# A change to a kernel

A Trainium2 kernel in raw Bass. Each change is traced through the code before it is run; then its result is given, and at the end why.

## The inputs

From the reference program:

~~~python
D_MODEL = 2048
BATCH = 1
SEQ = 256
DEPTH = 2
DEC_BATCH = 8
DEC_SEQ = 8
PAST_LEN = 2048
PAGE_SIZE = 128
N_META = 16
N_EVEN = (DEPTH + 1) // 2
N_ODD = DEPTH // 2
D_A = D_MODEL // 2
H_A = 8
BS_A = D_A // H_A
CONV_A = 4
C_RG = 8.0
D_B = D_MODEL // 2
H_B = 8
DK_B = D_B // H_B
DV_B = D_B // H_B
CHUNK_B = 64
LB_FLOOR = 1e-30
D_C = D_MODEL // 2
GROUP_C = 16
G_C = D_C // GROUP_C
P_C = 64
D_FF = ((8 * D_MODEL // 3 + 127) // 128) * 128
CONV_F = 3
EPS = 1e-6
EVEN_SPLITS = (D_A, D_A, D_B, D_B, D_B, D_B)
EVEN_SPLIT_IDX = tuple(int(v) for v in np.cumsum(EVEN_SPLITS)[:-1])
kernel_name = "hybrid_rglru_hgrn2_s5_convffn_step"
F32 = jnp.float32
~~~

The reference program's inputs, by name, type and shape:

~~~text
x_prompt: float32 [1, 256, 2048]
x_sample: float32 [8, 8, 2048]
state_a_conv: float32 [1, 8, 3, 1024]
state_a_h: float32 [1, 8, 1024]
state_b_S: float32 [1, 8, 8, 128, 128]
state_c_re: float32 [1, 8, 64, 64]
state_c_im: float32 [1, 8, 64, 64]
state_ffn_conv: float32 [2, 8, 2, 5504]
meta_tokens: float32 [16, 2048]
g_mix: float32 [2, 2048]
w_in_e: float32 [1, 2048, 6144]
conv_a_w: float32 [1, 4, 1024]
conv_a_b: float32 [1, 1024]
w_ra: float32 [1, 8, 128, 128]
b_ra: float32 [1, 8, 128]
w_ia: float32 [1, 8, 128, 128]
b_ia: float32 [1, 8, 128]
lam_a: float32 [1, 1024]
lb_logits: float32 [1, 1024]
gn_b: float32 [1, 1024]
w_out_e: float32 [1, 2048, 2048]
w_in_c: float32 [1, 2048, 1024]
lam_re: float32 [1, 64, 64]
lam_im: float32 [1, 64, 64]
log_dt: float32 [1, 64]
bmat_re: float32 [1, 64, 64, 16]
bmat_im: float32 [1, 64, 64, 16]
cmat_re: float32 [1, 64, 16, 64]
cmat_im: float32 [1, 64, 16, 64]
d_skip: float32 [1, 1024]
w_glu_v: float32 [1, 1024, 2048]
w_glu_g: float32 [1, 1024, 2048]
g_ffn: float32 [2, 2048]
w_up: float32 [2, 2048, 5504]
w_gate: float32 [2, 2048, 5504]
conv_f_w: float32 [2, 3, 5504]
conv_f_b: float32 [2, 5504]
w_down: float32 [2, 5504, 2048]
g_final: float32 [2048]
~~~

## The kernel

This version passes the check below. Parts that the changes do not touch are left out, as marked.

~~~python
import numpy as np
import concourse.bass as bass
from concourse import mybir
from contextlib import ExitStack
F32 = mybir.dt.float32
F32R = mybir.dt.float32r
ALU = mybir.AluOpType
ACT = mybir.ActivationFunctionType
ds = bass.ds
P = 128
D = 2048
DC = D // P
META, SEQ = 16, 256
TP = META + SEQ
NS, LS = 8, 8
T = TP + NS * LS
DA = D // 2
HEADS = DA // P
FFC = 43
DFF = FFC * P
EPS = 1e-6
C_RG = 8.0
RING = 4
TILE_K = 8
TW = TILE_K * P
PARTS = [(0, 15), (15, 14), (29, 14)]
G5, C5, P5 = 64, 16, 64
PAIRS = G5 // 2
CH = 16
NCH = T // CH
PCH = TP // CH
UNITS = PCH + NS
POOL_HEAD, DVE_HEAD, ROW_TURNS = 16, 33, 6
CREDIT = 4
BANK_CREDIT = 3
COL = {}
# ... lines 37 to 43 left out
PCOLS = _n
class Steps:
    def __init__(self, eng, sem):
        self.eng, self.sem, self.base, self.k, self.i, self.per = eng, sem, 0, 0, None, 0
    def then(self, ins):
        ins.then_inc(self.sem, 1)
        self.k += 1
        if self.i is None:
            self.eng.wait_ge(self.sem, self.base + self.k)
        else:
            self.eng.wait_ge(self.sem, self.i * self.per + (self.base + self.k))
    def enter(self, i, per):
        self.base += self.k
        self.k, self.i, self.per = 0, i, per
    def leave(self, turns):
        assert self.k == self.per, (self.k, self.per)
        self.base += turns * self.per
        self.k, self.i = 0, None
class Phase:
    def __init__(self, name, bodies, tiles, groups, banks, tile0, group0):
        self.name, self.bodies, self.tiles, self.groups, self.banks = name, bodies, tiles, groups, banks
        self.tile0, self.group0 = tile0, group0
    def tile(self, i, j):
        return i * self.tiles + (self.tile0 + j)
    def slot_use(self, i, j):
        return i * (self.tiles // RING) + ((self.tile0 + j) // RING + 1)
    def group(self, i, r):
        return i * self.groups + (self.group0 + r)
    def bank(self, r):
        return r % self.banks
def plan():
    out, t, g = {}, 0, 0
    rows = [("head", HEADS, 12, 6, 3), ("wout", 8, 4, 2, 2)]
    ffn = lambda l: [x for p, (_, n) in enumerate(PARTS)
                     for x in ((f"up{l}{p}", n, 4, 2, 2), (f"down{l}{p}", 8, 4, 2, 2))]
    rows += ffn(0) + [("win", 4, 4, 2, 2), ("glu", 8, 4, 4, 4)] + ffn(1)
    for name, b, ti, gr, banks in rows:
        out[name] = Phase(name, b, ti, gr, banks, t, g)
        t += b * ti
        g += b * gr
    return out, t
def halves(n):
    return [(0, (n + 1) // 2), ((n + 1) // 2, n // 2)]
def conv_row_parts(total, own):
    out = []
    for q in range(-(-total // P)):
        a, b = q * P, min(total, (q + 1) * P)
        if a < own:
            out.append((q, 0, min(b, own) - a, "p", a))
        if b > own:
            lo = max(a, own)
            out.append((q, lo - a, b - lo, "s", lo - own))
    return out
STORES_A = len(conv_row_parts(216, 24)) + 2
STORES_F = len(conv_row_parts(774, 86))
STORES_C = 4
def build(nc, a, o):
    PH, _ = plan()
    ctx = ExitStack()
    with ctx:
        def sb(name, shape, dt=F32):
            return ctx.enter_context(nc.sbuf_tensor(name, shape, dt))
        def sem(name):
            return ctx.enter_context(nc.semaphore(name))
        X = sb("X", [P, DC, T])
# ... lines 109 to 112 left out
        ident = sb("ident", [P, P])
# ... lines 114 to 120 left out
        tiny = sb("tiny", [P, 12, HEADS])
        rate, lbm, oml = tiny[:, 0, :], tiny[:, 1, :], tiny[:, 2, :]
        arena = nc.sbuf_base
        arena += -arena % 32
        def place(name, shape, at, dt=F32):
            t = nc.alloc_sbuf_tensor_at(name, shape, dt, offset=arena + at)
            size = 4 * int(np.prod(shape[1:]))
            assert arena + at + size <= nc.sbuf_usable_end, (name, arena + at + size - nc.sbuf_usable_end)
            return t, at + size + (-size % 32)
        act, at_h = place("act", [P, 16, 2, T], 0, F32R)
        h, at_u = place("h", [P, DC, 2, T], at_h, F32R)
        def union(at, *items):
            out = []
            for name, shape in items:
                t, at = place(name, shape, at)
                out.append(t)
            return out
# ... lines 138 to 145 left out
        XC, RT = union(14 * slot_bytes, ("XC", [P, T]), ("RT", [P, T]))
        GG, = union(15 * slot_bytes, ("GG", [P, 2, T]))
        UPW = 2 + TP + NS * (2 + LS)
        UP, CV, GT, AC, SF, NCF, srow, orow = union(
            at_u, ("UP", [P, UPW]), ("CV", [P, UPW]), ("GT", [P, T]), ("AC", [P, T]),
            ("SF", [P, NS * 2, FFC]), ("NCF", [P, 1 + NS, 2, FFC]), ("srow", [P, 6, P]), ("orow", [P, 7, P]))
        xs, _ = place("xs", [P, 2, PAIRS, T], 0)
        U5, CTm, BTm, A5, st5, ys5, tmp5, io5o = union(
            at_u, ("U5", [P, 8, T]), ("CTm", [P, 8, 2, P]), ("BTm", [P, 8, 2, P]), ("A5", [P, 2, 2, PAIRS]),
            ("st5", [P, NS, 2, PAIRS]), ("ys5", [P, 2, T]), ("tmp5", [P, 2, 2 * PAIRS * NS]), ("io5o", [2 * PAIRS, 9, P]))
        r5, CN, CX, Bn, BX, B2, io5, zz = union(
            0, ("r5", [PAIRS, 16, P]), ("CN", [P, 2, 8, P5]), ("CX", [P, 2, 8, P]), ("Bn", [P, 2, PAIRS, C5]),
            ("BX", [P, 2, 8, P]), ("B2", [P, 2, PAIRS, C5]), ("io5", [2 * PAIRS, NS, P]), ("zz", [P, 4, PAIRS]))
        GS, VT = union(at_u, ("GS", [P, T]), ("VT", [P, T]))
        yg, yo = union(at_u, ("yg", [P, 2, T]), ("yo", [P, 3, D]))
        bank = [ctx.enter_context(nc.psum_tensor(f"bank{i}", [P, 512], F32)) for i in range(8)]
        BA = (bank[3], bank[4])
        BM = (bank[5], bank[6])
        BO = bank[7]
        landed = [sem(f"landed{s}") for s in range(RING)]
        rounded = sem("rounded")
        split = sem("split")
        used = sem("used")
        evac = sem("evac")
        h_hi, h_lo = sem("h_hi"), sem("h_lo")
        act_hi, act_lo = sem("act_hi"), sem("act_lo")
# ... lines 172 to 188 left out
        u_ready, s_done, inter = sem("u_ready"), sem("s_done"), sem("inter")
        sbg, oo, oms, oinv, osq, ob = sem("sbg"), sem("oo"), sem("oms"), sem("oinv"), sem("osq"), sem("ob")
        wr_in, ss_in, s_out = sem("wr_in"), sem("ss_in"), sem("s_out")
        up_in, cv0, cv2, gelu, prod = sem("up_in"), sem("cv0"), sem("cv2"), sem("gelu"), sem("prod")
        sf_in, sf_t, sf_c = sem("sf_in"), sem("sf_t"), sem("sf_c")
        nc_t, nc_c, nc_v = sem("nc_t"), sem("nc_c"), sem("nc_v")
        in5, a5v, a5a, t5, c5, x5, x5a, x5v = (sem(n) for n in ("in5", "a5v", "a5a", "t5", "c5", "x5", "x5a", "x5v"))
        scan5, fs_t, fs_c, y5, y5v, y5g = (sem(n) for n in ("scan5", "fs_t", "fs_c", "y5", "y5v", "y5g"))
        gsig = sem("gsig")
        yg_done, y_t, y_c = sem("yg_done"), sem("y_t"), sem("y_c")
        block = ctx.enter_context(nc.Block())
        def one(t, c):
            return t[:, ds(c, 1), :].rearrange("p a t -> p (a t)")
        def part(t, c, r):
            return t[:, ds(c, 1), r, :].rearrange("p a t -> p (a t)")
        def col(name, k=0):
            return prm[:, COL[name] + k:COL[name] + k + 1]
        def dcol(name, i, k=0):
            return prm[:, ds(i + (COL[name] + k), 1)]
        def padded(t, start, pitch):
            return t[:, start:start + NS * pitch].rearrange("p (s w) -> p s w", w=pitch)
        def samples(t):
            return t[:, TP:T].rearrange("p (s w) -> p s w", w=LS)
        def bands(t, d):
            return t[:, 0:T].rearrange("p (c w) -> p c w", w=CH)[:, :, d:CH]
        XAs, CTs = padded(XA, 3 + TP, 3 + LS), padded(CT, 3 + TP, 3 + LS)
        UPs, CVs = padded(UP, 2 + TP, 2 + LS), padded(CV, 2 + TP, 2 + LS)
        NORMS = {"head": 0, "up00": 1, "win": 2, "up10": 3, "final": 4}
        @block.sync
        def _(e):
            flat = lambda x: x.rearrange("(c p) -> c p", p=P)
            rowsets = [
                [(a["g_mix"].rearrange("l (c p) -> (l c) p", p=P), 32), (a["g_ffn"].rearrange("l (c p) -> (l c) p", p=P), 32),
                 (flat(a["g_final"]), 16)],
                *[[(a["conv_f_w"].rearrange("l k (c p) -> (l k c) p", p=P)[86 * q:86 * q + 86], 86)] for q in range(3)],
                [(a["conv_f_b"].rearrange("l (c p) -> (l c) p", p=P), 86)],
                [(a["conv_a_w"][0].rearrange("k (c p) -> (k c) p", p=P), 32), (flat(a["conv_a_b"][0]), 8),
                 (a["b_ra"][0], 8), (a["b_ia"][0], 8), (flat(a["lam_a"][0]), 8), (flat(a["lb_logits"][0]), 8),
                 (flat(a["gn_b"][0]), 8), (flat(a["d_skip"][0]), 8)],
                [(a["state_a_h"][0].rearrange("s (c p) -> (s c) p", p=P), 64)],
                *[[(a["state_a_conv"][0].rearrange("s r (c p) -> (s r c) p", p=P)[96 * q:96 * q + 96], 96)] for q in range(2)],
            ]
            e.dma_start(ident[:], a["c_ident"]).then_inc(consts_in, 16)
            e.dma_start(masks[:], a["c_masks"]).then_inc(consts_in, 16)
            xp, xsm = a["x_prompt"][0], a["x_sample"].rearrange("s t d -> (s t) d")
            for dst, src in ((xin[0:META, 0, :], a["meta_tokens"]), (xin[META:P, 0, :], xp[0:P - META]),
                             (xin[:, 1, :], xp[P - META:2 * P - META]), (xin[0:META, 2, :], xp[2 * P - META:SEQ]),
                             (xin[META:META + NS * LS, 2, :], xsm)):
                e.dma_start(dst, src).then_inc(x_in, 16)
            for q, sets in enumerate(rowsets):
                r = 0
                for src, n in sets:
                    e.dma_start(rows[r:r + n, q, :], src).then_inc(rows_in, 16)
                    r += n
            def load(ph, i, j, w, k0, kn, c):
                e.wait_ge(split, ph.tile(i, j) + 1)
                e.dma_start(raw[:, j % RING, 0:kn * P].rearrange("p (k n) -> p k n", k=kn),
                            w[k0 * P:(k0 + kn) * P, ds(c, P)].rearrange("(k p) n -> p k n", p=P)) \
                    .then_inc(landed[j % RING], 16)
            ph = PH["head"]
            columns = [2 * DA, 3 * DA, 4 * DA, 0, 5 * DA, DA]
            with e.Fori(0, HEADS) as i:
                for j in range(12):
                    load(ph, i, j, a["w_in_e"][0], 8 * (j % 2), 8, (i + 1) * P + (columns[j // 2] - P))
            with e.Fori(0, 8) as i:
                for j in range(4):
                    load(PH["wout"], i, j, a["w_out_e"][0], 8 * (j % 2), 8, i * (2 * P) + (j // 2) * P)
            def ffn(l):
                for p, (f0, n) in enumerate(PARTS):
                    with e.Fori(0, n) as i:
                        for j in range(4):
                            load(PH[f"up{l}{p}"], i, j, a["w_up" if j < 2 else "w_gate"][l], 8 * (j % 2), 8, i * P + f0 * P)
                    with e.Fori(0, 8) as i:
                        for j in range(4):
                            k0, kn = halves(n)[j % 2]
                            load(PH[f"down{l}{p}"], i, j, a["w_down"][l], f0 + k0, kn, i * (2 * P) + (j // 2) * P)
            ffn(0)
            with e.Fori(0, 4) as i:
                for j in range(4):
                    load(PH["win"], i, j, a["w_in_c"][0], 8 * (j % 2), 8, i * (2 * P) + (j // 2) * P)
            with e.Fori(0, 8) as i:
                for j in range(4):
                    load(PH["glu"], i, j, a["w_glu_v" if j % 2 == 0 else "w_glu_g"][0], 0, 8, i * (2 * P) + (j // 2) * P)
            ffn(1)
        @block.scalar
        def _(e):
            sc = nc.scalar
            def round_tile(ph, i, j):
                e.wait_ge(landed[j % RING], (ph.slot_use(i, j) + 1) * 16)
                e.wait_ge(used, ph.tile(i, j) + 1 + RING)
                sc.activation(wh[:, j % RING, :], raw[:, j % RING, :], ACT.Copy).then_inc(rounded, 1)
            def hi_of_x(ph, i, r, g, c):
                e.wait_ge(evac, ph.group(i, r) + 1 + BANK_CREDIT)
                sc.activation(part(h, c, 0), one(X, c), ACT.Copy, scale=prm[:, ds(c + g, 1)]).then_inc(h_hi, 1)
            def norm_root(n):
                e.wait_ge(ms_inv, n + 1)
                sc.activation(rs[:], rs[:], ACT.Sqrt).then_inc(rstd, 1)
# ... lines 286 to 352 left out
            def store_rows(src, parts, dst_p, dst_s):
                for q, r0, n, whose, to in parts:
                    dst = dst_p if whose == "p" else dst_s
                    e.dma_start(dst[to:to + n], src[r0:r0 + n, q, :]).then_inc(out_dma, 16)
# ... lines 357 to 365 left out
            def ffn(l, gnext):
# ... lines 367 to 371 left out
                for p, (f0, n) in enumerate(PARTS):
                    ph = PH[f"up{l}{p}"]
                    cc = l * FFC + f0
                    with e.Fori(0, n) as i:
                        for j in range(4):
# ... lines 377 to 382 left out
                            if j == 2:
                                e.wait_ge(cv2, i + (cc + 1))
                                sc.activation(CV[:, 0:UPW - 2], CV[:, 0:UPW - 2], ACT.Gelu_apprx_tanh).then_inc(gelu, 1)
                            if j == 3:
                                e.wait_ge(prod, i + (cc + 1))
                                sc.activation(part(act, i, 0), AC[:], ACT.Copy).then_inc(act_hi, 1)
                    ph = PH[f"down{l}{p}"]
                    last = p == len(PARTS) - 1
                    with e.Fori(0, ph.bodies - (last and l == 1)) as i:
                        for j in range(4):
                            round_tile(ph, i, j)
                            if last and gnext is not None and j % 2:
                                hi_of_x(ph, i, j // 2, gnext, i * 2 + j // 2)
                e.wait_ge(out_dma, 16 * (STORES_A if l == 0 else STORES_A + STORES_F + STORES_C))
                for q in range(7):
                    w = min(P, 774 - q * P)
                    e.wait_ge(nc_t, 3 + l * 7 + q + 1)
                    sc.activation(orow[0:w, q, :], BM[q % 2][0:w, 0:P], ACT.Copy).then_inc(nc_c, 1)
                e.wait_ge(nc_c, 3 + l * 7 + 7)
                store_rows(orow, conv_row_parts(774, 86), o["p_f_conv"][l].rearrange("s r (c p) -> (s r c) p", p=P),
                           o["s_f_conv"][l].rearrange("s r (c p) -> (s r c) p", p=P))
            ffn(0, COL["g_mix"] + DC)
            norm_root(NORMS["win"])
            e.wait_ge(a5v, 1)
            sc.activation(r5[:, 3, 0:2], r5[:, 2, 0:2], ACT.Exp).then_inc(a5a, 1)
            e.wait_ge(a5v, 2)
            sc.activation(r5[:, 6, :], r5[:, 5, :], ACT.Exp).then_inc(a5a, 1)
            e.wait_ge(a5v, 3)
            sc.activation(r5[:, 10, :], r5[:, 9, :], ACT.Sin)
            sc.activation(r5[:, 11, :], r5[:, 9, :], ACT.Sin, scale=0.5).then_inc(a5a, 1)
            ph = PH["win"]
            with e.Fori(0, ph.bodies) as i:
                for j in range(4):
                    round_tile(ph, i, j)
            for k in range(PAIRS):
                e.wait_ge(x5, 2 * k + 1)
                sc.activation(xs[:, 0, k, :], (BA if k % 2 == 0 else BM)[0][:, 0:T], ACT.Copy).then_inc(x5a, 1)
            for s in range(9):
                e.wait_ge(fs_t, s + 1)
                sc.activation(io5o[:, s, :], BM[s % 2][0:2 * PAIRS, 0:P], ACT.Copy).then_inc(fs_c, 1)
            e.wait_ge(fs_c, 9)
            for r, (np_, ns_) in enumerate((("p_c_re", "s_c_re"), ("p_c_im", "s_c_im"))):
                e.dma_start(o[np_][0, 0].rearrange("(q g) p -> q (g p)", g=2), io5o[32 * r:32 * r + 32, 0, :]).then_inc(out_dma, 16)
                e.dma_start(o[ns_][0].rearrange("s (q g) p -> q s (g p)", g=2), io5o[32 * r:32 * r + 32, 1:9, :]).then_inc(out_dma, 16)
            for c in range(8):
                e.wait_ge(y5v, c + 1)
                sc.activation(ys5[:, c % 2], ys5[:, c % 2], ACT.Gelu_apprx_tanh).then_inc(y5g, 1)
                e.wait_ge(y5g, c + 1)
                sc.activation(act[:, c, 0, :], ys5[:, c % 2], ACT.Copy).then_inc(act_hi, 1)
            ph = PH["glu"]
            with e.Fori(0, ph.bodies) as i:
                for j in range(4):
                    round_tile(ph, i, j)
                    if j % 2:
                        e.wait_ge(used, ph.tile(i, j) + 1 + CREDIT)
                        sc.activation(GS[:], bank[j][:, 0:T], ACT.Sigmoid).then_inc(gsig, 1)
                        hi_of_x(ph, i, j, COL["g_ffn"] + DC, i * 2 + j // 2)
            ffn(1, None)
            norm_root(NORMS["final"])
            e.wait_ge(out_dma, 16 * (STORES_A + 2 * STORES_F + STORES_C))
            for c in range(DC):
                e.wait_ge(y_t, c + 1)
                sc.activation(yo[:, 0:2, c * P:(c + 1) * P], bank[c % 2][:, 0:256].rearrange("p (a n) -> p a n", a=2), ACT.Copy)
                sc.activation(yo[0:64, 2, c * P:(c + 1) * P], bank[c % 2][0:64, 256:384], ACT.Copy).then_inc(y_c, 1)
                if c % 4 == 3:
                    c0, c1 = (c - 3) * P, (c + 1) * P
# ... lines 449 to 455 left out
        def _(e):
            gp = nc.gpsimd
            st = Steps(e, pchain)
            def square(xc, first):
                if first:
                    gp.tensor_tensor(ssq[:], xc, xc, ALU.mult).then_inc(ssq_added, 1)
                else:
                    st.then(gp.tensor_tensor(sq[:], xc, xc, ALU.mult))
                    gp.tensor_tensor(ssq[:], ssq[:], sq[:], ALU.add).then_inc(ssq_added, 1)
            for c in range(DC):
                e.wait_ge(x_c, c + 1)
# ... lines 467 to 470 left out
            with e.Fori(0, HEADS) as i:
# ... lines 472 to 501 left out
                e.wait_ge(mu, n)
                gp.tensor_tensor(IG[:, 1:T], IG[:, 1:T], RT[:, 1:T], ALU.mult).then_inc(b_ready, 1)
                st.leave(HEADS)
            def squares(ph, groups, norm):
                e.wait_ge(ms_done, norm)
                st.then(gp.memset(ssq[:], 0.0))
                with e.Fori(0, ph.bodies) as i:
                    st.enter(i, 2)
                    for r in range(2):
                        e.wait_ge(evac, ph.group(i, groups[r]) + 1 + BANK_CREDIT)
                        e.wait_ge(ssq_added, i * 2 + (norm * DC + r))
                        square(one(X, i * 2 + r), False)
                    st.leave(ph.bodies)
            def load_past(l):
                src = a["state_ffn_conv"][l].rearrange("s r (c p) -> (s r c) p", p=P)
                for q in range(6):
                    w = min(P, 688 - q * P)
                    e.dma_start(srow[0:w, q, :], src[q * P:q * P + w]).then_inc(sf_in, 16)
# ... lines 520 to 528 left out
            for r, n in enumerate(("bmat_re", "bmat_im")):
                e.dma_start(Bn[:, r], a[n][0].rearrange("(q g) p c -> (g p) q c", g=2)).then_inc(in5, 16)
            for r, n in enumerate(("cmat_re", "cmat_im")):
                e.dma_start(CN[:, r], a[n][0].rearrange("(j g) c p -> (g c) j p", g=8)).then_inc(in5, 16)
            for r, n in enumerate(("state_c_re", "state_c_im")):
                e.dma_start(io5[32 * r:32 * r + 32], a[n][0].rearrange("s (q g) p -> q s (g p)", g=2)).then_inc(in5, 16)
            e.wait_ge(y5v, 8)
            e.wait_ge(out_dma, 16 * (STORES_A + STORES_F + STORES_C))
            load_past(1)
            squares(PH["glu"], (1, 3), 3)
            squares(PH["down12"], (0, 1), 4)
        @block.vector
        def _(e):
            v = nc.vector
            st = Steps(e, dchain)
            def split_tile(ph, i, j):
                e.wait_ge(rounded, ph.tile(i, j) + 1 + RING)
                v.tensor_tensor(wl[:, j % RING, :], raw[:, j % RING, :], wh[:, j % RING, :].bitcast(F32), ALU.subtract) \
                    .then_inc(split, 1)
            def multiplied(ph, i, j):
                e.wait_ge(used, ph.tile(i, j) + 1 + CREDIT)
            def lo_of_x(c, g, hn):
                e.wait_ge(h_hi, hn)
                hi = part(h, c, 0).bitcast(F32)
                v.scalar_tensor_tensor(out=part(h, c, 1), in0=one(X, c), scalar=prm[:, ds(c + g, 1)], in1=hi,
                                       op0=ALU.mult, op1=ALU.subtract).then_inc(h_lo, 1)
            def norm_inverse(n):
                e.wait_ge(ms_done, n + 1)
                st.then(v.tensor_scalar(rs[:], BO[:, 0:T], 1.0 / D, EPS, ALU.mult, ALU.add))
                v.reciprocal(rs[:], rs[:]).then_inc(ms_inv, 1)
                e.wait_ge(rstd, n + 1)
# ... lines 560 to 566 left out
            for c in range(DC):
                e.wait_ge(x_t, c + 1)
                v.tensor_copy(X[:, c, :], bank[c % 2][:, 0:T]).then_inc(x_c, 1)
            e.wait_ge(rows_t, 9)
            e.wait_ge(x_t, DC)
# ... lines 572 to 618 left out
                def take(dst, r):
                    multiplied(ph, i, 2 * r + 1)
                    v.tensor_tensor(dst, bank[ph.bank(r)][:, 0:T], rs[:], ALU.mult).then_inc(evac, 1)
                    e.wait_ge(evac, ph.group(i, r) + 1 + BANK_CREDIT)
                def band(d):
                    w = CH - d
                    e.wait_ge(a_ready, i * CH + (d + 3))
                    wt = BA[d % 2][:, 0:NCH * w].rearrange("p (c w) -> p c w", w=w)
                    vals = bands(V, 0)[:, :, 0:w]
                    if d == 0:
                        v.tensor_tensor(bands(OB, 0), wt, vals, ALU.mult).then_inc(a_used, 1)
                        e.wait_ge(a_used, i * CH + (d + 3))
                    else:
                        v.tensor_tensor(W[:, 0:NCH * w].rearrange("p (c w) -> p c w", w=w), wt, vals, ALU.mult).then_inc(a_used, 1)
                        e.wait_ge(a_used, i * CH + (d + 3))
                        st.then(v.tensor_tensor(bands(OB, d), bands(OB, d), W[:, 0:NCH * w].rearrange("p (c w) -> p c w", w=w), ALU.add))
# ... lines 635 to 727 left out
            def add_to_x(ph, i, r, j, g, norm):
                c = i * 2 + r
                multiplied(ph, i, j)
                v.tensor_tensor(one(X, c), one(X, c), bank[ph.bank(r)][:, 0:T], ALU.add).then_inc(evac, 1)
                if g is not None:
                    lo_of_x(c, g, i * 2 + (norm * DC + r + 1))
# ... lines 734 to 796 left out
            R = lambda k: r5[:, k, :]
# ... lines 798 to 817 left out
            v.tensor_scalar(R(9), R(9), pi, -pi, ALU.min, ALU.max).then_inc(a5v, 1)
            e.wait_ge(a5a, 3)
            st.then(v.tensor_tensor(R(11), R(11), R(11), ALU.mult))
            st.then(v.tensor_scalar(R(11), R(11), -2.0, 1.0, ALU.mult, ALU.add))
# ... lines 822 to 833 left out
            st.then(v.tensor_tensor(R(9), R(9), R(10), ALU.subtract))
            v.tensor_tensor(R(9), R(9), R(14), ALU.mult).then_inc(a5v, 1)
            for r in range(2):
                for g in range(2):
                    ins = v.tensor_scalar(CX[:, r].rearrange("p j (g x) -> p j g x", g=2)[:, :, g, :], CN[:, r],
                                          masks[:, 2 * r + g:2 * r + g + 1], None, ALU.mult)
            ins.then_inc(a5v, 1)
            e.wait_ge(out_dma, 16 * (STORES_A + STORES_F))
            ph = PH["win"]
            with e.Fori(0, ph.bodies) as i:
                for j in range(4):
                    split_tile(ph, i, j)
                    if j % 2:
                        multiplied(ph, i, j)
                        v.tensor_tensor(one(U5, i * 2 + j // 2), bank[ph.bank(j // 2)][:, 0:T], rs[:], ALU.mult).then_inc(evac, 1)
            e.wait_ge(t5, 1)
            az = BM[0][:, 0:4 * PAIRS].rearrange("p (k n) -> p k n", k=4)
            v.tensor_copy(A5[:, 0, 0, :], az[:, 0, :])
            v.tensor_copy(A5[:, 0, 1, :], az[:, 0, :])
            v.tensor_scalar(A5[:, 1, 0, :], az[:, 1, :], -1.0, None, ALU.mult)
            v.tensor_copy(A5[:, 1, 1, :], az[:, 1, :])
            v.tensor_copy(zz[:, 0:2, :], az[:, 2:4, :]).then_inc(c5, 1)
            e.wait_ge(c5, 1)
            zb = lambda k: zz[:, k, :].unsqueeze(2).to_broadcast([P, PAIRS, C5])
            v.tensor_tensor(B2[:, 0], Bn[:, 0], zb(0), ALU.mult)
            st.then(v.tensor_tensor(B2[:, 1], Bn[:, 1], zb(1), ALU.mult))
            st.then(v.tensor_tensor(B2[:, 0], B2[:, 0], B2[:, 1], ALU.subtract))
            st.then(v.tensor_tensor(B2[:, 1], Bn[:, 1], zb(0), ALU.mult))
            st.then(v.tensor_tensor(Bn[:, 0], Bn[:, 0], zb(1), ALU.mult))
            st.then(v.tensor_tensor(B2[:, 1], B2[:, 1], Bn[:, 0], ALU.add))
            for r in range(2):
                for g in range(2):
                    rowsl = slice(g * P5, (g + 1) * P5)
                    ins = v.tensor_copy(BX[rowsl, r].rearrange("p j (q g c) -> p (j q) g c", q=4, g=2)[:, :, g, :], B2[rowsl, r])
            ins.then_inc(a5v, 1)
            for b in range(8):
                dst = (CTm if b < 4 else BTm)[:, b % 2 * 4:b % 2 * 4 + 4, b % 4 // 2, :]
                e.wait_ge(t5, b + 2)
                v.tensor_copy(dst, BM[(b + 1) % 2][:].rearrange("p (j n) -> p j n", j=4)).then_inc(c5, 1)
            e.wait_ge(t5, 10)
            v.tensor_copy(st5.rearrange("p s r k -> p (s r k)"), BM[1][:]).then_inc(c5, 1)
            for k in range(PAIRS):
                e.wait_ge(x5, 2 * k + 2)
                v.tensor_copy(xs[:, 1, k, :], (BA if k % 2 == 0 else BM)[1][:, 0:T]).then_inc(x5v, 1)
            e.wait_ge(x5a, PAIRS)
            e.wait_ge(x5v, PAIRS)
            e.wait_ge(c5, 10)
            def step5(prev, cur, shape):
                if len(shape) == 3:
                    A = lambda k: A5[:, k].unsqueeze(3).to_broadcast([P, 2, PAIRS, NS])
                    m = lambda k: tmp5[:, k, :].rearrange("p (r q s) -> p r q s", r=2, q=PAIRS)
                else:
                    A = lambda k: A5[:, k]
                    m = lambda k: tmp5[:, k, 0:2 * PAIRS].rearrange("p (r q) -> p r q", r=2)
                v.tensor_tensor(m(0), A(0), prev, ALU.mult)
                v.tensor_tensor(m(1)[:, 0], A(1)[:, 0], prev[:, 1], ALU.mult)
                st.then(v.tensor_tensor(m(1)[:, 1], A(1)[:, 1], prev[:, 0], ALU.mult))
                st.then(v.tensor_tensor(m(0), m(0), m(1), ALU.add))
                st.then(v.tensor_tensor(cur, cur, m(0), ALU.add))
            xss = xs[:, :, :, TP:T].rearrange("p r q (s w) -> p r q s w", w=LS)
            s0 = st5.rearrange("p s r q -> p r q s")
            for w in range(LS):
                prev = s0 if w == 0 else xss[:, :, :, :, w - 1]
                step5(prev, xss[:, :, :, :, w], (2, PAIRS, NS))
            at = lambda t: xs[:, :, :, t]
            for t in range(1, 4):
                step5(at(t - 1), at(t), (2, PAIRS))
            dat = lambda i, k: xs[:, :, :, ds(i * 4 + k, 1)].rearrange("p r q a -> p r (q a)")
            with e.Fori(0, (TP - 4) // 4) as i:
                st.enter(i, 12)
                for k in range(4, 8):
                    step5(dat(i, k - 1), dat(i, k), (2, PAIRS))
                st.leave((TP - 4) // 4)
            v.tensor_copy(tmp5[:, 0, 0:1], tmp5[:, 1, 0:1]).then_inc(scan5, 1)
            for c in range(8):
                if c >= 2:
                    e.wait_ge(act_lo, 16 + FFC + c - 1)
                e.wait_ge(y5, c + 1)
                v.scalar_tensor_tensor(out=ys5[:, c % 2], in0=U5[:, c, :], scalar=col("d_skip", c), in1=BA[c % 2][:, 0:T],
                                       op0=ALU.mult, op1=ALU.add).then_inc(y5v, 1)
                e.wait_ge(act_hi, 16 + FFC + c + 1)
                v.tensor_tensor(act[:, c, 1, :], ys5[:, c % 2], act[:, c, 0, :].bitcast(F32), ALU.subtract).then_inc(act_lo, 1)
            ph = PH["glu"]
            with e.Fori(0, ph.bodies) as i:
                st.enter(i, 2)
# ... lines 919 to 935 left out
        def _(e):
            pe = nc.tensor
            def tile(ph, i, j, kn, x, b, first, last):
                e.wait_ge(split, ph.tile(i, j) + 1 + CREDIT)
                slot, out = j % RING, bank[b][:, 0:T]
                for k in range(kn):
                    hi, lo = x(k)
                    whi, wlo = wh[:, slot, k * P:(k + 1) * P], wl[:, slot, k * P:(k + 1) * P]
                    pe.matmul(out, whi, hi, start=first and k == 0, stop=False)
                    pe.matmul(out, whi, lo, start=False, stop=False)
                    ins = pe.matmul(out, wlo, hi, start=False, stop=last and k == kn - 1)
                ins.then_inc(used, 1)
            def free(ph, i, r):
                e.wait_ge(evac, ph.group(i, r) + (1 + BANK_CREDIT - ph.banks))
            def from_h(k0):
                return lambda k: (h[:, k0 + k, 0, :], h[:, k0 + k, 1, :])
            def from_act(k0):
                return lambda k: (act[:, k0 + k, 0, :], act[:, k0 + k, 1, :])
            def mean_squares(n):
                e.wait_ge(ssq_added, (n + 1) * DC)
                pe.matmul(BO[:, 0:T], ones[:], ssq[:], start=True, stop=True).then_inc(ms_done, 1)
# ... lines 957 to 978 left out
                def band(d):
                    w = CH - d
                    e.wait_ge(p_ready, i * CH + (d + 1))
                    e.wait_ge(a_used, i * CH + (d + 1))
                    pe.matmul(BA[d % 2][:, 0:NCH * w], ones[:], PB[:, d % 2, 0:NCH * w], start=True, stop=True).then_inc(a_ready, 1)
# ... lines 984 to 1006 left out
                def with_state(us):
                    for u in us:
                        if u < PCH:
                            e.wait_ge(s_done, i * (UNITS + 1) + (u + 1))
                            c0, w, S = u * CH, CH, SR[:, u % 8, :]
                        else:
                            e.wait_ge(ss_in, n * 16)
                            c0, w, S = TP + (u - PCH) * LS, LS, SS[:, u - PCH, :]
                        pe.matmul(BO[:, c0:c0 + w], S, QF[:, c0:c0 + w], start=True, stop=True).then_inc(inter, 1)
# ... lines 1016 to 1064 left out
            def ffn(l):
# ... lines 1066 to 1090 left out
                for q in range(7):
                    w = min(P, 774 - q * P)
                    if q >= 2:
                        e.wait_ge(nc_c, 3 + l * 7 + q - 1)
                    pe.transpose(BM[q % 2][0:w, 0:P], flat[:, q * P:q * P + w], ident[:]).then_inc(nc_t, 1)
            ffn(0)
            mean_squares(NORMS["win"])
# ... lines 1098 to 1104 left out
            e.wait_ge(nc_c, 10)
            e.wait_ge(a5v, 5)
            for k, r in enumerate((12, 13, 8, 9)):
                ins = pe.transpose(BM[0][:, k * PAIRS:(k + 1) * PAIRS], r5[:, r, :], ident[0:PAIRS, 0:PAIRS])
            ins.then_inc(t5, 1)
            for b in range(8):
                if b:
                    e.wait_ge(c5, b)
                if b == 4:
                    e.wait_ge(a5v, 6)
                src = (CX if b < 4 else BX)[:, b % 4 // 2]
                for k in range(4):
                    ins = pe.transpose(BM[(b + 1) % 2][:, k * P:(k + 1) * P], src[:, b % 2 * 4 + k, :], ident[:])
                ins.then_inc(t5, 1)
            e.wait_ge(c5, 8)
            e.wait_ge(in5, 16 * 9)
            for s in range(NS):
                ins = pe.transpose(BM[1][:, s * 64:(s + 1) * 64], io5[:, s, :], ident[0:64, 0:64])
            ins.then_inc(t5, 1)
            e.wait_ge(evac, PH["glu"].group(0, 0) + BANK_CREDIT)
            e.wait_ge(c5, 10)
            for k in range(PAIRS):
                j, q = k // 4, k % 4
                for r in range(2):
                    if k >= 2:
                        e.wait_ge((x5a, x5v)[r], k - 1)
                    pe.matmul((BA if k % 2 == 0 else BM)[r][:, 0:T], BTm[32 * q:32 * q + 32, j, r, :],
                              U5[32 * q:32 * q + 32, j, :], start=True, stop=True).then_inc(x5, 1)
            e.wait_ge(scan5, 1)
            for s in range(9):
                t = TP - 1 if s == 0 else TP + LS * s - 1
                if s >= 2:
                    e.wait_ge(fs_c, s - 1)
                pe.transpose(BM[s % 2][0:2 * PAIRS, 0:P], xs[:, :, :, t].rearrange("p r q -> p (r q)"), ident[:]).then_inc(fs_t, 1)
            for c in range(8):
                if c >= 2:
                    e.wait_ge(y5v, c - 1)
                for q in range(4):
                    for r in range(2):
                        ins = pe.matmul(BA[c % 2][32 * q:32 * q + 32, 0:T], CTm[:, c, r, 32 * q:32 * q + 32],
                                        xs[:, r, 4 * c + q, :], start=r == 0, stop=r == 1)
                ins.then_inc(y5, 1)
            e.wait_ge(act_lo, 16 + FFC + 8)
            ph = PH["glu"]
            with e.Fori(0, ph.bodies) as i:
                for j in range(4):
                    free(ph, i, j)
                    tile(ph, i, j, 8, from_act(0), j, True, True)
# ... lines 1153 to 1161 left out
_INS = ["x_prompt", "x_sample", "state_a_conv", "state_a_h", "state_b_S", "state_c_re", "state_c_im", "state_ffn_conv",
# ... lines 1163 to 1165 left out
_OUTS = [("y_prompt", (1, SEQ, D)), ("y_sample", (NS, LS, D))] + [
# ... lines 1167 to 1169 left out
def kernel(**inputs):
# ... lines 1171 to 1179 left out
    a = {n: nc.dram_tensor(f"in_{n}", x.shape, mybir.dt.from_np(x.dtype), kind="ExternalInput").ap() for n, x in arrays.items()}
    o = {n: nc.dram_tensor(f"out_{n}", shape, F32, kind="ExternalOutput").ap() for n, shape in _OUTS}
# ... lines 1182 to 1185 left out
~~~

## The check

Each version is built for the chip and then run in the instruction-level simulator with its race detector on. The run must end, and the outputs must be finite and agree with the reference within bounds. A version can fail by a data race, a semaphore race, a deadlock, NaN or inf, wrong values, a read of memory that it has not written, or a refusal by the build. The simulator fills memory that was never written with NaN and refuses most reads of bytes that still belong to an earlier tile.

## Change 1, to the kernel above

~~~diff
--- before.py
+++ after.py
@@ -27,6 +27,8 @@
 G5, C5, P5 = 64, 16, 64
 PAIRS = G5 // 2
 CH = 16
+POOL_PAIRS = 8
+DEAD = META - 2
 NCH = T // CH
 PCH = TP // CH
 UNITS = PCH + NS
@@ -150,9 +152,10 @@
             at_u, ("UP", [P, UPW]), ("CV", [P, UPW]), ("GT", [P, T]), ("AC", [P, T]),
             ("SF", [P, NS * 2, FFC]), ("NCF", [P, 1 + NS, 2, FFC]), ("srow", [P, 6, P]), ("orow", [P, 7, P]))
         xs, _ = place("xs", [P, 2, PAIRS, T], 0)
-        U5, CTm, BTm, A5, st5, ys5, tmp5, io5o = union(
+        U5, CTm, BTm, A5, st5, ys5, tmp5, car5, A16 = union(
             at_u, ("U5", [P, 8, T]), ("CTm", [P, 8, 2, P]), ("BTm", [P, 8, 2, P]), ("A5", [P, 2, 2, PAIRS]),
-            ("st5", [P, NS, 2, PAIRS]), ("ys5", [P, 2, T]), ("tmp5", [P, 2, 2 * PAIRS * NS]), ("io5o", [2 * PAIRS, 9, P]))
+            ("st5", [P, NS, 2, PAIRS]), ("ys5", [P, 2, T]), ("tmp5", [P, 2, 2 * PAIRS * (TP // CH)]), ("car5", [P, 2, PAIRS, TP // CH - 1]), ("A16", [P, 2, 2, PAIRS]))
+        io5o, = union(at_u + 4 * (8 * T + 16 * P), ("io5o", [2 * PAIRS, 9, P]))
         r5, CN, CX, Bn, BX, B2, io5, zz = union(
             0, ("r5", [PAIRS, 16, P]), ("CN", [P, 2, 8, P5]), ("CX", [P, 2, 8, P]), ("Bn", [P, 2, PAIRS, C5]),
             ("BX", [P, 2, 8, P]), ("B2", [P, 2, PAIRS, C5]), ("io5", [2 * PAIRS, NS, P]), ("zz", [P, 4, PAIRS]))
@@ -162,6 +165,7 @@
         BA = (bank[3], bank[4])
         BM = (bank[5], bank[6])
         BO = bank[7]
+        YBANK = (0, 1, 2, 3, 4, 7, 0, 1)
         landed = [sem(f"landed{s}") for s in range(RING)]
         rounded = sem("rounded")
         split = sem("split")
@@ -192,8 +196,8 @@
         up_in, cv0, cv2, gelu, prod = sem("up_in"), sem("cv0"), sem("cv2"), sem("gelu"), sem("prod")
         sf_in, sf_t, sf_c = sem("sf_in"), sem("sf_t"), sem("sf_c")
         nc_t, nc_c, nc_v = sem("nc_t"), sem("nc_c"), sem("nc_v")
-        in5, a5v, a5a, t5, c5, x5, x5a, x5v = (sem(n) for n in ("in5", "a5v", "a5a", "t5", "c5", "x5", "x5a", "x5v"))
-        scan5, fs_t, fs_c, y5, y5v, y5g = (sem(n) for n in ("scan5", "fs_t", "fs_c", "y5", "y5v", "y5g"))
+        in5, a5v, a5a, t5, c5, x5, x5a = (sem(n) for n in ("in5", "a5v", "a5a", "t5", "c5", "x5", "x5a"))
+        scan5, scan5p, a16, fs_t, fs_c, y5, y5v, y5g = (sem(n) for n in ("scan5", "scan5p", "a16", "fs_t", "fs_c", "y5", "y5v", "y5g"))
         gsig = sem("gsig")
         yg_done, y_t, y_c = sem("yg_done"), sem("y_t"), sem("y_c")
         block = ctx.enter_context(nc.Block())
@@ -214,6 +218,47 @@
         XAs, CTs = padded(XA, 3 + TP, 3 + LS), padded(CT, 3 + TP, 3 + LS)
         UPs, CVs = padded(UP, 2 + TP, 2 + LS), padded(CV, 2 + TP, 2 + LS)
         NORMS = {"head": 0, "up00": 1, "win": 2, "up10": 3, "final": 4}
+        def scan_pairs(eng, st, q0, q1):
+            nq, n = q1 - q0, TP // CH
+            def step(coef, prev, cur, cols, add_to=None):
+                if cols == 1:
+                    A = lambda k: coef[:, k, :, q0:q1]
+                    m = lambda k: tmp5[:, k, 2 * n * q0:2 * n * q0 + 2 * nq].rearrange("p (r q) -> p r q", r=2)
+                else:
+                    A = lambda k: coef[:, k, :, q0:q1].unsqueeze(3).to_broadcast([P, 2, nq, cols])
+                    m = lambda k: tmp5[:, k, 2 * n * q0:2 * n * q0 + 2 * nq * cols].rearrange("p (r q c) -> p r q c", r=2, q=nq)
+                eng.tensor_tensor(m(0), A(0), prev, ALU.mult)
+                eng.tensor_tensor(m(1)[:, 0], A(1)[:, 0], prev[:, 1], ALU.mult)
+                st.then(eng.tensor_tensor(m(1)[:, 1], A(1)[:, 1], prev[:, 0], ALU.mult))
+                if add_to is None:
+                    st.then(eng.tensor_tensor(m(0), m(0), m(1), ALU.add))
+                    st.then(eng.tensor_tensor(cur, cur, m(0), ALU.add))
+                else:
+                    st.then(eng.tensor_tensor(cur, m(0), m(1), ALU.add))
+                    st.then(eng.tensor_tensor(add_to, add_to, cur, ALU.add))
+            xp = xs[:, :, q0:q1, 0:TP].rearrange("p r q (c w) -> p r q c w", w=CH)
+            xsm = xs[:, :, q0:q1, TP:T].rearrange("p r q (s w) -> p r q s w", w=LS)
+            at = lambda v, w: v[:, :, :, :, ds(w, 1)].rearrange("p r q c a -> p r q (c a)")
+            step(A5, st5.rearrange("p s r q -> p r q s")[:, :, q0:q1], xsm[:, :, :, :, 0], NS)
+            with st.eng.Fori(0, LS - 1) as i:
+                st.enter(i, 3)
+                step(A5, at(xsm, i), at(xsm, i + 1), NS)
+                st.leave(LS - 1)
+            with st.eng.Fori(0, CH - 1) as i:
+                st.enter(i, 3)
+                step(A5, at(xp, i), at(xp, i + 1), n)
+                st.leave(CH - 1)
+            last = lambda c: xs[:, :, q0:q1, ds(c * CH + (CH - 1), 1)].rearrange("p r q a -> p r (q a)")
+            with st.eng.Fori(0, n - 1) as i:
+                st.enter(i, 3)
+                step(A16, last(i), last(i + 1), 1)
+                st.leave(n - 1)
+            car = car5[:, :, q0:q1]
+            step(A5, xp[:, :, :, 0:n - 1, CH - 1], car, n - 1, xp[:, :, :, 1:n, 0])
+            with st.eng.Fori(0, CH - 2) as i:
+                st.enter(i, 3)
+                step(A5, car, car, n - 1, at(xp, i + 1)[:, :, :, 1:n])
+                st.leave(CH - 2)
         @block.sync
         def _(e):
             flat = lambda x: x.rearrange("(c p) -> c p", p=P)
@@ -415,8 +460,14 @@
                 for j in range(4):
                     round_tile(ph, i, j)
             for k in range(PAIRS):
-                e.wait_ge(x5, 2 * k + 1)
-                sc.activation(xs[:, 0, k, :], (BA if k % 2 == 0 else BM)[0][:, 0:T], ACT.Copy).then_inc(x5a, 1)
+                for r in range(2):
+                    e.wait_ge(x5, 2 * k + r + 1)
+                    sc.activation(xs[:, r, k, :], (BA if k % 2 == 0 else BM)[r][:, 0:T], ACT.Copy).then_inc(x5a, 1)
+            for c in range(8):
+                e.wait_ge(y5v, c + 1)
+                sc.activation(ys5[:, c % 2], ys5[:, c % 2], ACT.Gelu_apprx_tanh).then_inc(y5g, 1)
+                e.wait_ge(y5g, c + 1)
+                sc.activation(act[:, c, 0, :], ys5[:, c % 2], ACT.Copy).then_inc(act_hi, 1)
             for s in range(9):
                 e.wait_ge(fs_t, s + 1)
                 sc.activation(io5o[:, s, :], BM[s % 2][0:2 * PAIRS, 0:P], ACT.Copy).then_inc(fs_c, 1)
@@ -424,11 +475,6 @@
             for r, (np_, ns_) in enumerate((("p_c_re", "s_c_re"), ("p_c_im", "s_c_im"))):
                 e.dma_start(o[np_][0, 0].rearrange("(q g) p -> q (g p)", g=2), io5o[32 * r:32 * r + 32, 0, :]).then_inc(out_dma, 16)
                 e.dma_start(o[ns_][0].rearrange("s (q g) p -> q s (g p)", g=2), io5o[32 * r:32 * r + 32, 1:9, :]).then_inc(out_dma, 16)
-            for c in range(8):
-                e.wait_ge(y5v, c + 1)
-                sc.activation(ys5[:, c % 2], ys5[:, c % 2], ACT.Gelu_apprx_tanh).then_inc(y5g, 1)
-                e.wait_ge(y5g, c + 1)
-                sc.activation(act[:, c, 0, :], ys5[:, c % 2], ACT.Copy).then_inc(act_hi, 1)
             ph = PH["glu"]
             with e.Fori(0, ph.bodies) as i:
                 for j in range(4):
@@ -532,6 +578,11 @@
                 e.dma_start(CN[:, r], a[n][0].rearrange("(j g) c p -> (g c) j p", g=8)).then_inc(in5, 16)
             for r, n in enumerate(("state_c_re", "state_c_im")):
                 e.dma_start(io5[32 * r:32 * r + 32], a[n][0].rearrange("s (q g) p -> q s (g p)", g=2)).then_inc(in5, 16)
+            e.wait_ge(a16, 1)
+            e.wait_ge(c5, 10)
+            e.wait_ge(x5a, 2 * POOL_PAIRS)
+            scan_pairs(gp, st, 0, POOL_PAIRS)
+            gp.memset(tmp5[:, 0, 0:1], 0.0).then_inc(scan5p, 1)
             e.wait_ge(y5v, 8)
             e.wait_ge(out_dma, 16 * (STORES_A + STORES_F + STORES_C))
             load_past(1)
@@ -854,6 +905,18 @@
             v.tensor_copy(A5[:, 1, 1, :], az[:, 1, :])
             v.tensor_copy(zz[:, 0:2, :], az[:, 2:4, :]).then_inc(c5, 1)
             e.wait_ge(c5, 1)
+            re, im, tr, ti, t2 = A16[:, 0, 0, :], A16[:, 1, 1, :], zz[:, 2, :], zz[:, 3, :], A16[:, 1, 0, :]
+            v.tensor_copy(re, A5[:, 0, 0, :])
+            st.then(v.tensor_copy(im, A5[:, 1, 1, :]))
+            for _ in range(4):
+                v.tensor_tensor(tr, re, re, ALU.mult)
+                v.tensor_tensor(ti, im, im, ALU.mult)
+                st.then(v.scalar_tensor_tensor(out=t2, in0=re, scalar=2.0, in1=im, op0=ALU.mult, op1=ALU.mult))
+                v.tensor_tensor(re, tr, ti, ALU.subtract)
+                st.then(v.tensor_copy(im, t2))
+            v.tensor_copy(A16[:, 0, 1, :], re)
+            v.tensor_scalar(A16[:, 1, 0, :], im, -1.0, None, ALU.mult).then_inc(a16, 1)
+            e.wait_ge(a16, 1)
             zb = lambda k: zz[:, k, :].unsqueeze(2).to_broadcast([P, PAIRS, C5])
             v.tensor_tensor(B2[:, 0], Bn[:, 0], zb(0), ALU.mult)
             st.then(v.tensor_tensor(B2[:, 1], Bn[:, 1], zb(1), ALU.mult))
@@ -872,44 +935,15 @@
                 v.tensor_copy(dst, BM[(b + 1) % 2][:].rearrange("p (j n) -> p j n", j=4)).then_inc(c5, 1)
             e.wait_ge(t5, 10)
             v.tensor_copy(st5.rearrange("p s r k -> p (s r k)"), BM[1][:]).then_inc(c5, 1)
-            for k in range(PAIRS):
-                e.wait_ge(x5, 2 * k + 2)
-                v.tensor_copy(xs[:, 1, k, :], (BA if k % 2 == 0 else BM)[1][:, 0:T]).then_inc(x5v, 1)
-            e.wait_ge(x5a, PAIRS)
-            e.wait_ge(x5v, PAIRS)
             e.wait_ge(c5, 10)
-            def step5(prev, cur, shape):
-                if len(shape) == 3:
-                    A = lambda k: A5[:, k].unsqueeze(3).to_broadcast([P, 2, PAIRS, NS])
-                    m = lambda k: tmp5[:, k, :].rearrange("p (r q s) -> p r q s", r=2, q=PAIRS)
-                else:
-                    A = lambda k: A5[:, k]
-                    m = lambda k: tmp5[:, k, 0:2 * PAIRS].rearrange("p (r q) -> p r q", r=2)
-                v.tensor_tensor(m(0), A(0), prev, ALU.mult)
-                v.tensor_tensor(m(1)[:, 0], A(1)[:, 0], prev[:, 1], ALU.mult)
-                st.then(v.tensor_tensor(m(1)[:, 1], A(1)[:, 1], prev[:, 0], ALU.mult))
-                st.then(v.tensor_tensor(m(0), m(0), m(1), ALU.add))
-                st.then(v.tensor_tensor(cur, cur, m(0), ALU.add))
-            xss = xs[:, :, :, TP:T].rearrange("p r q (s w) -> p r q s w", w=LS)
-            s0 = st5.rearrange("p s r q -> p r q s")
-            for w in range(LS):
-                prev = s0 if w == 0 else xss[:, :, :, :, w - 1]
-                step5(prev, xss[:, :, :, :, w], (2, PAIRS, NS))
-            at = lambda t: xs[:, :, :, t]
-            for t in range(1, 4):
-                step5(at(t - 1), at(t), (2, PAIRS))
-            dat = lambda i, k: xs[:, :, :, ds(i * 4 + k, 1)].rearrange("p r q a -> p r (q a)")
-            with e.Fori(0, (TP - 4) // 4) as i:
-                st.enter(i, 12)
-                for k in range(4, 8):
-                    step5(dat(i, k - 1), dat(i, k), (2, PAIRS))
-                st.leave((TP - 4) // 4)
-            v.tensor_copy(tmp5[:, 0, 0:1], tmp5[:, 1, 0:1]).then_inc(scan5, 1)
+            e.wait_ge(x5a, 2 * PAIRS)
+            scan_pairs(v, st, POOL_PAIRS, PAIRS)
+            v.memset(tiny[:, 11, 6:7], 0.0).then_inc(scan5, 1)
             for c in range(8):
                 if c >= 2:
                     e.wait_ge(act_lo, 16 + FFC + c - 1)
                 e.wait_ge(y5, c + 1)
-                v.scalar_tensor_tensor(out=ys5[:, c % 2], in0=U5[:, c, :], scalar=col("d_skip", c), in1=BA[c % 2][:, 0:T],
+                v.scalar_tensor_tensor(out=ys5[:, c % 2], in0=U5[:, c, :], scalar=col("d_skip", c), in1=bank[YBANK[c]][:, 0:T],
                                        op0=ALU.mult, op1=ALU.add).then_inc(y5v, 1)
                 e.wait_ge(act_hi, 16 + FFC + c + 1)
                 v.tensor_tensor(act[:, c, 1, :], ys5[:, c % 2], act[:, c, 0, :].bitcast(F32), ALU.subtract).then_inc(act_lo, 1)
@@ -1127,23 +1161,24 @@
                 j, q = k // 4, k % 4
                 for r in range(2):
                     if k >= 2:
-                        e.wait_ge((x5a, x5v)[r], k - 1)
+                        e.wait_ge(x5a, 2 * (k - 2) + r + 1)
                     pe.matmul((BA if k % 2 == 0 else BM)[r][:, 0:T], BTm[32 * q:32 * q + 32, j, r, :],
                               U5[32 * q:32 * q + 32, j, :], start=True, stop=True).then_inc(x5, 1)
             e.wait_ge(scan5, 1)
+            e.wait_ge(scan5p, 1)
+            for c in range(8):
+                if c >= 6:
+                    e.wait_ge(y5v, c - 5)
+                for q in range(4):
+                    for r in range(2):
+                        ins = pe.matmul(bank[YBANK[c]][32 * q:32 * q + 32, 0:T], CTm[:, c, r, 32 * q:32 * q + 32],
+                                        xs[:, r, 4 * c + q, :], start=r == 0, stop=r == 1)
+                ins.then_inc(y5, 1)
             for s in range(9):
                 t = TP - 1 if s == 0 else TP + LS * s - 1
                 if s >= 2:
                     e.wait_ge(fs_c, s - 1)
                 pe.transpose(BM[s % 2][0:2 * PAIRS, 0:P], xs[:, :, :, t].rearrange("p r q -> p (r q)"), ident[:]).then_inc(fs_t, 1)
-            for c in range(8):
-                if c >= 2:
-                    e.wait_ge(y5v, c - 1)
-                for q in range(4):
-                    for r in range(2):
-                        ins = pe.matmul(BA[c % 2][32 * q:32 * q + 32, 0:T], CTm[:, c, r, 32 * q:32 * q + 32],
-                                        xs[:, r, 4 * c + q, :], start=r == 0, stop=r == 1)
-                ins.then_inc(y5, 1)
             e.wait_ge(act_lo, 16 + FFC + 8)
             ph = PH["glu"]
             with e.Fori(0, ph.bodies) as i:
~~~

### Trace

1. The hunks, in order.
   - Constants `POOL_PAIRS = 8` and `DEAD` (not used in the printed lines).
   - Union at `at_u`: `tmp5` grows to [P, 2, 1088], `car5` and `A16` are added, `io5o` is re-placed at `at_u + 4 * (8 * T + 16 * P)`.
   - `YBANK = (0, 1, 2, 3, 4, 7, 0, 1)`; semaphore `x5v` goes, `scan5p` and `a16` come.
   - New `scan_pairs`: chunked scan, run on GpSimd for pairs 0-7 and on VectorE for 8-31.
   - ScalarE copies both halves of `xs`, and its `y5v`/`y5g`/`act` loop moves ahead of the `fs_t`/`fs_c` loop.
   - GpSimd waits on `a16`, `c5`, `x5a`, scans, then raises `scan5p`.
   - VectorE computes `A16`, drops its `xs` copies and the old scan, and reads `bank[YBANK[c]]`.
   - TensorE: `x5a` waits are renumbered, and the `y5` matmuls move ahead of the `fs_t` transposes.

2. Space. The new union is 10752 + 8192 + 8192 + 512 + 2048 + 2688 + 8704 + 4096 + 512 = 45696 bytes, against 41088 before, so 4608 more. The base allocations are partly left out, so the total against `nc.sbuf_usable_end` cannot be formed. This stays a small open risk.

3. Does `io5o` overlay anything live? Its offset is 10752 + 8192 = 18944, the start of `BTm`, and it takes 4608 of the 8192 bytes there. `BTm` is last read by the `x5` matmuls. ScalarE writes `io5o` only after `fs_t`, which follows those matmuls and the scans. The wait `e.wait_ge(fs_t, s + 1)` closes this.

4. `A16`. `A5` is complete at `e.wait_ge(c5, 1)`. Each of the four passes writes `tr`, `ti` and `t2`, waits, then writes `re` and `im`, and waits again. Four squarings give A^16. The last lines set rows re, re, -im, im, the same layout as `A5`. Scratch `zz[:, 2:4]` sits at bytes 41216-41471 of the arena, inside `xs` half 0. ScalarE writes `xs` only after `x5`, whose matmuls follow `e.wait_ge(c5, 10)`, and VectorE raises that after these reads. Ordered.

5. Do the `x5` banks rotate safely? At k = 2, r = 0 the wait is `x5a` >= 1, the copy of pair 0 half 0. At r = 1 it is 2. At k = 31, r = 1 it is 60, the copy of pair 29 half 1 from the same bank. ScalarE issues r inside k, so the counts match.

6. `scan_pairs` arithmetic. n = 272 / 16 = 17. GpSimd uses `tmp5` elements 0-271 of each row and VectorE 272-1087 (272 + 2*24*17 = 1088), so the parts are disjoint. Both forms of `step` call `st.then` three times, matching `st.enter(i, 3)`. The local scan covers w = 1..15. The `A16` loop carries chunk ends 0 to 16. `car` then corrects positions 0 through 14 of chunks 1-16, and position 15 already holds its carry. The recurrence is right.

7. Who holds pairs 0-7 when GpSimd starts? `e.wait_ge(x5a, 2 * POOL_PAIRS)` means 16 copies, which is pairs 0-7 with both halves. VectorE waits for 64. `st5` is covered by `c5` >= 10. TensorE waits for both `scan5` and `scan5p` before the y matmuls. GpSimd touches SBUF only, so its memory access is legal.

8. Y banks. c = 0..5 use banks 0, 1, 2, 3, 4, 7; c = 6 reuses bank 0 after `y5v` >= 1 and c = 7 reuses bank 1 after `y5v` >= 2. Banks 3 and 4 were last read by the `x5a` copies, which VectorE awaited before `scan5`. Banks 0-2 belong to the weight phases, whose evacuation is awaited at `PH["glu"].group(0, 0)`. Bank 7 was last consumed for the norm before `win`. No conflict shows.

9. The moved loops. Which bytes does ScalarE now write before the transposes have read? `place("act", [P, 16, 2, T], 0, F32R)` and `place("xs", [P, 2, PAIRS, T], 0)` both start at arena offset 0. `act[:, c, 0, :]` starts at element 672c, and `xs[:, 0, k, :]` at 336k. So `act[:, c, 0]` is `xs[:, 0, 2c]`, and `act[:, c, 1]` is `xs[:, 0, 2c + 1]`. The eight writes cover `xs` half 0, pairs 0-15.

10. Against the y matmuls this is safe: matmul c reads pairs 4c..4c+3, and pair 2c was read by matmul c // 2, no later than c. ScalarE's `e.wait_ge(y5v, c + 1)` places the write after it.

11. Against the final-state transposes: `pe.transpose(BM[s % 2][0:2 * PAIRS, 0:P], xs[:, :, :, t].rearrange("p r q -> p (r q)"), ...)` reads all 32 pairs of both halves. Before the change these nine reads preceded the y matmuls on TensorE, and ScalarE drained them (`fs_c` to 9) before its first `act` write. The moved blocks remove that order.

12. First trips by hand. TensorE runs c = 0..5 freely, then needs `y5v` >= 1 at c = 6 and >= 2 at c = 7. VectorE raises `y5v` to 1 after y(0). ScalarE applies Gelu, raises `y5g`, and writes `act[:, 0, 0]`, the bytes of `xs[:, 0, 0, :]`. VectorE waits for `act_hi`, writes `act[:, 0, 1]` over `xs[:, 0, 1]`, then goes on to c = 1 and raises `y5v` to 2. So the writes of c = 0 do come before y(7).

13. Is that enough to call them ordered with s = 0? For c = 0, yes: the `act[:, 0]` writes precede `y5v` = 2, so the transpose at t = 271 reads `act` data, not the state. For c = 1 onward, s = 0 and s = 1 carry no wait after `y5v` >= 2. ScalarE's write of `act[:, 1, 0]` to `xs[:, 0, 2]` and the transpose's read of that row at t = 271 have no semaphore between them. The same holds for c = 2..7. The SBUF accesses are from different engines, which the Trainium skill describes as running in parallel and ordered only by semaphores.

14. The remaining trips. s >= 2 waits for `fs_c` >= 1, which ScalarE raises only after its whole y loop. The c = 0..7 `act[:, c, 0]` writes are then done, so `p_c_re` and `s_c_re` are wrong for pairs 0-15 as well. No wait cycle appears: y needs `act_hi`, which ScalarE raises without `fs_t`.

15. Weighing. The unordered `act` writes against the s = 0 and s = 1 transposes exist on every schedule, and a race detector meets them at the access, before any output comparison. The overwritten states would be the wrong values behind it. A build refusal over space is a lesser possibility. The forecast is a data race on the bytes shared by `xs` and `act`.

Verdict before the run: it fails with a data race (chance of passing: 3 in 100).

### Result

The version failed with a data race.

~~~text
RaceCondition: Single-core race (core 0)
READ(xs_91) without proper synchronization with prior op WRITE(act_49) which is Activation instruction #860, but this READ is only synchronized with Activation instructions through #858.
Prior Instruction I-1710 : ACT Activation wait:S[y5g]>=2 out=[dt.float32r@act_49_set+672:[[10752, 128], [1, 336]]] in=[dt.float32@ys5_97_set+336:[[672, 128], [1, 336]], 0, 1, 0] func=ActivationFunctionType.Copy  update:S[act_hi]++1
Current Instruction I-7076 :  PE Matmult out=[dt.float32@bank5_set:[[512, 64], [1, 128]]] in=[dt.float32@ident_set:[[128, 128], [1, 128]], dt.float32@xs_91_set+271:[[21504, 128], [336, 64]]] start_tensor_calc=True stop_tensor_calc=True is_transpose=True tile_size=(128, 64) tile_position=(0, 0)  update:S[fs_t]++1
~~~

## Trying a fix

Step 13 found this fault: I-1710 is the c = 1 write of `act[:, 1, 0]` (element 672), and I-7076 is the s = 0 transpose at t = 271. Both moved loops must go back behind the `fs_t`/`fs_c` loops, since moving only one side would deadlock.

~~~diff
--- before.py
+++ after.py
@@ -464,9 +464,4 @@
                     e.wait_ge(x5, 2 * k + r + 1)
                     sc.activation(xs[:, r, k, :], (BA if k % 2 == 0 else BM)[r][:, 0:T], ACT.Copy).then_inc(x5a, 1)
-            for c in range(8):
-                e.wait_ge(y5v, c + 1)
-                sc.activation(ys5[:, c % 2], ys5[:, c % 2], ACT.Gelu_apprx_tanh).then_inc(y5g, 1)
-                e.wait_ge(y5g, c + 1)
-                sc.activation(act[:, c, 0, :], ys5[:, c % 2], ACT.Copy).then_inc(act_hi, 1)
             for s in range(9):
                 e.wait_ge(fs_t, s + 1)
@@ -476,4 +471,9 @@
                 e.dma_start(o[np_][0, 0].rearrange("(q g) p -> q (g p)", g=2), io5o[32 * r:32 * r + 32, 0, :]).then_inc(out_dma, 16)
                 e.dma_start(o[ns_][0].rearrange("s (q g) p -> q s (g p)", g=2), io5o[32 * r:32 * r + 32, 1:9, :]).then_inc(out_dma, 16)
+            for c in range(8):
+                e.wait_ge(y5v, c + 1)
+                sc.activation(ys5[:, c % 2], ys5[:, c % 2], ACT.Gelu_apprx_tanh).then_inc(y5g, 1)
+                e.wait_ge(y5g, c + 1)
+                sc.activation(act[:, c, 0, :], ys5[:, c % 2], ACT.Copy).then_inc(act_hi, 1)
             ph = PH["glu"]
             with e.Fori(0, ph.bodies) as i:
@@ -1167,4 +1167,9 @@
             e.wait_ge(scan5, 1)
             e.wait_ge(scan5p, 1)
+            for s in range(9):
+                t = TP - 1 if s == 0 else TP + LS * s - 1
+                if s >= 2:
+                    e.wait_ge(fs_c, s - 1)
+                pe.transpose(BM[s % 2][0:2 * PAIRS, 0:P], xs[:, :, :, t].rearrange("p r q -> p (r q)"), ident[:]).then_inc(fs_t, 1)
             for c in range(8):
                 if c >= 6:
@@ -1175,9 +1180,4 @@
                                         xs[:, r, 4 * c + q, :], start=r == 0, stop=r == 1)
                 ins.then_inc(y5, 1)
-            for s in range(9):
-                t = TP - 1 if s == 0 else TP + LS * s - 1
-                if s >= 2:
-                    e.wait_ge(fs_c, s - 1)
-                pe.transpose(BM[s % 2][0:2 * PAIRS, 0:P], xs[:, :, :, t].rearrange("p r q -> p (r q)"), ident[:]).then_inc(fs_t, 1)
             e.wait_ge(act_lo, 16 + FFC + 8)
             ph = PH["glu"]
~~~

ScalarE now drains all nine transposes through `fs_c` before its first `act` write, and TensorE issues the transposes before any y matmul, so both engines meet the loops in one order. No count, bank or byte total changes, and the chunked scan, `YBANK` and the GpSimd share stay. The remaining risk is a second fault that the race hid, such as wrong scan values or an unordered reuse later on. The recurrence checks out by hand, so a pass is likely. Chance of passing: 88 in 100.

The patched version passed the check.

The run confirms that restoring the order closes the race and that the outputs agree, though not on a chip. It cures the fault and gives up the change's early start of the y matmuls and activations; the chunked scan, `YBANK` and the GpSimd share stay. "must go back" is too strong: all nine transposes could precede the y matmuls without `fs_c` waits, given PSUM columns for a ninth block, leaving ScalarE's activations first.

## Why change 1 failed

The rule comes from the code: `act` and `xs` share bytes, so semaphores have to order each `act` write after the transposes that read those bytes. The Trainium skill adds that engines synchronise only through semaphores. In the kernel before the change, ScalarE passed `e.wait_ge(fs_c, 9)` before its first `act` write.

A chip would be harmed too (not run): the c = 0 write always precedes the s = 0 transpose, so pair 0's state is already lost.

The trace in hindsight. Steps 11 to 13 decided it, on the offsets of step 9; step 13 named the exact pair of accesses.

Step 9 is false where it says "The eight writes cover `xs` half 0, pairs 0-15": ScalarE's eight writes cover the even pairs only, and VectorE's eight `act[:, c, 1]` writes cover the odd ones.

Step 14 is false in part: "`p_c_re` and `s_c_re` are wrong for pairs 0-15 as well". `p_c_re` comes from s = 0, whose transpose is ordered only after the c = 0 writes, so only pairs 0 and 1 are certainly lost; the rest race. The same holds for s = 1, the first sample. Even for s >= 2, `fs_c` covers ScalarE's writes and, through `y5v` >= 8, VectorE's up to c = 6, so VectorE's last write, `act[:, 7, 1]` on pair 15, is not ordered.

The space doubt of step 2 is settled: the version ran. The overwritten states, which step 15 places behind the race, are absent from the patched version, where the transposes come before every `act` write.

To carry over. When a loop that writes one buffer is moved ahead of reads of another, compare their arena offsets, and find the waits (or, on one engine, an explicit drain) that hold every overlapping write until each read of the old bytes is done, trip by trip.
